# A change to a kernel

A Trainium2 kernel in raw Bass. Each change is traced through the code before it is run; then its result is given, and at the end why.

## The inputs

From the reference program:

~~~python
D_MODEL = 1024
BATCH = 1
SEQ = 512
DEPTH = 1
N_META = 16
CONV_WIDTH = 3
D_CONV = D_MODEL
CONV_GROUPS = 16
SB_HEAD_DIM = 64
SB_HEADS = 16
D_ATTN = SB_HEADS * SB_HEAD_DIM
N_BRANCH = 2
D_IN = 3 * D_CONV + 3 * D_ATTN + N_BRANCH * D_MODEL
D_FF = 2816
Q_BLOCK = 128
RMS_EPS = 1e-6
CHUNK = 64
SSM_WIDTH = 1024
SSM_GROUP = 16
SSM_GROUPS = SSM_WIDTH // SSM_GROUP
SSM_STATE = 64
DT_MIN = 1e-3
DT_MAX = 1e-1
MLA_HEADS = 16
QK_NOPE = 64
QK_ROPE = 32
V_HEAD = 64
Q_LORA = 256
KV_LORA = 256
MLA_WIDTH = MLA_HEADS * V_HEAD
ROPE_BASE = 10000.0
EPS = 1e-6
IN_SPLITS = (SSM_WIDTH, SSM_WIDTH, Q_LORA, KV_LORA, QK_ROPE, MLA_WIDTH, D_MODEL, D_MODEL)
IN_WIDTH = sum(IN_SPLITS)
_drawn_inputs = setup_inputs
def setup_inputs(seed=0):
    out = dict(first_inputs(seed))
    for name, value in second_inputs(seed + 1).items():
        if name != "x":
            out[name + "_2"] = value
    return out
def setup_inputs(seed=0):
    import zlib
    import numpy as np
    out = dict(_drawn_inputs(seed))
    spreads = {}
    factors = {'b_gate': 8.0,
     'b_ada_2': 6.686,
     'g_pre_2': 8.0,
     'ssm_log_dt_2': 34.12,
     'ssm_a_re_2': 64.0,
     'ssm_a_im_2': 24.296,
     'ssm_b_re_2': 36.664,
     'ssm_b_im_2': 37.4,
     'ssm_c_re_2': 35.4,
     'ssm_c_im_2': 37.784,
     'b_glu_2': 62.835,
     'g_q_norm_2': 8.0,
     'g_kv_norm_2': 8.0,
     'g_post_2': 50.31}
    for name, (base, spread) in spreads.items():
        noise = np.random.default_rng([zlib.crc32(name.encode()), seed]).standard_normal(out[name].shape)
        drawn = base * np.exp(spread * noise) if base else spread * noise
        out[name] = __import__('jax').numpy.asarray(drawn.astype(out[name].dtype))
    for name, factor in factors.items():
        out[name] = (out[name] * factor).astype(out[name].dtype)
    return out
~~~

## The kernel

This version passes the check below. Parts that the changes do not touch are left out, as marked.

~~~python
from contextlib import ExitStack
import concourse.bass as bass
from concourse import mybir
import numpy as np
F32 = mybir.dt.float32
F32R = mybir.dt.float32r
I32 = mybir.dt.int32
ALU = mybir.AluOpType
ACT = mybir.ActivationFunctionType
AX = mybir.AxisListType
P = 128
D = 1024
DT = D // P
META = 16
SEQ = 512
L1 = META + SEQ
HALF = L1 // 2
# ... lines 18 to 22 left out
FT = FF // P
# ... lines 24 to 59 left out
SCORE = 1440
# ... lines 61 to 66 left out
GROUPS, GP, NS = 64, 16, 64
SUB = 8
NC = SEQ // SUB
PAIRS = GROUPS // 2
PT_ = PAIRS // DT
GT = GROUPS // DT
LATT = 256 // P
# ... lines 74 to 135 left out
def build(nc, weights, cond, params, tokens, bmat, cmat, positions, out):
    ctx = ExitStack()
    with ctx:
        def sem(name):
            return ctx.enter_context(nc.semaphore(name))
# ... lines 141 to 147 left out
        U = [40960 + UNIT * k for k in range(9)]
# ... lines 149 to 174 left out
        M1 = M0 + 4 * SCORE + 5120
# ... lines 176 to 180 left out
        SQ = sb("SQ", [P, 2, L1], M1 + 12704)
        KS = [KS0, sb("KS1", [P, KPAD], M1 + 12704, F32R)]
        M2 = M1 + 16928
        IDENT = sb("IDENT", [P, P], M2)
        ONES = sb("ONES", [P, P], M2 + 512)
        STAGE = sb("STAGE", [P, 2, P], M2 + 1024)
        NTRI = sb("NTRI", [P, P], M2 + 2048, F32R)
        NONE = sb("NONE", [P, P], M2 + 2560, F32R)
        CR = sb("CR", [P, 16], M2 + 3072)
        CHL = sb("CHL", [P, DT, 2], M2 + 3136, F32R)
        MST = sb("MST", [48, P], M2 + 1024)
        NP = params.shape[1]
        RSTD = sb("RSTD", [P, 8], M2 + 3200)
        PRM = sb("PRM", [P, NP], M2 + 3360)
        M3 = -(-(M2 + 3360 + NP * 4) // 32) * 32
        MB = sb("MB", [P, 24], M3)
        GG = sb("GG", [P, 16], M3 + 96)
        LATER = sb("LATER", [P, 432], M1 + 8480)
        GH = sb("GH", [P, 432], M1 + 8480 + 1728, F32R)
# ... lines 200 to 208 left out
        US = sb("US", [P, GROUPS, NC], V[2])
# ... lines 210 to 222 left out
        assert V[8] + 24576 + 4096 <= M2
        GST = sb("GST", [P, S2], M3 + 160)
        SA1 = sb("SA1", [P, L1], M1 + 4224)
# ... lines 226 to 231 left out
        def places(start, end):
            at = [start]
            def place(name, shape, dt=F32):
                size = 4 * int(np.prod(shape[1:]))
                t = sb(name, shape, at[0], dt)
                at[0] += -(-size // 32) * 32
                assert at[0] <= end, name
                return t
            return place, at
        place, at5 = places(V[5], V[6])
        UT = place("UT", [P, 2, SUB, NC])
        tk0 = place("TK0", [P, GT, P])
        BT = place("BT", [P, 2, PT_ * P])
        BPR = place("BPR", [P, PT_, GP, SUB])
        BPI = place("BPI", [P, PT_, GP, SUB])
        TK = [tk0, sb("TK1", [P, GT, P], V[5])]
        tables_at = U[3] + 2 * FT * SEQ * 4
        assert tables_at + 4 * PAIRS * (4 * 8 + SUB + 1) == M1
        place, _ = places(tables_at, M1)
        WAR_ = place("WAR_", [P, PAIRS, 8])
        WAI = place("WAI", [P, PAIRS, 8])
        WBR = place("WBR", [P, PAIRS, 8])
        WBI = place("WBI", [P, PAIRS, 8])
        PWI = place("PWI", [P, PAIRS, SUB + 1])
        place, _ = places(M3 + 160 + 2048, 212800)
        PWR = place("PWR", [P, PAIRS, SUB + 1])
        MAG, COS, SIN, FR, FI = (place(f"PAR{i}", [P, PAIRS]) for i in range(5))
        place, _ = places(U[4], U[5])
        DTT, LRDT, THETA, TURNS, SINH, ABR, ABI, DEN, PT1, PT2, NUM = (place(f"SM{i}", [P, PAIRS]) for i in range(11))
        TS = place("TS", [P, 2, 4 * PAIRS])
        BM = place("BM", [P, 2, PAIRS, GP])
        C1 = place("C1", [P, PAIRS, GP])
        C2 = place("C2", [P, PAIRS, GP])
        BQ = [place(f"BQ{x}", [P, PAIRS, GP]) for x in range(2)]
        place, _ = places(U[5], U[3] + FT * SEQ * 4)
        RVR = place("RVR", [P, PAIRS, SUB])
        RVI = place("RVI", [P, PAIRS, SUB])
        BQR = [place(f"BQR{k}", [P, PT_, GP, SUB]) for k in range(2)]
        BQI = [place(f"BQI{k}", [P, PT_, GP, SUB]) for k in range(2)]
        BQ_ALIVE = (U[4] - U[3]) // (SEQ * 4)
        assert BQ_ALIVE == 8
        place, _ = places(M1 + 8480, M1 + 8480 + 4 * L1)
        TURN = [place(f"TURN{i}", [P, PAIRS]) for i in range(4)]
# ... lines 275 to 280 stand in the diff
        K1 = place("K1", [P, PT_, SUB + 1, GP])
        K2 = place("K2", [P, PT_, SUB + 1, GP])
# ... lines 283 to 307 stand in the diff
        LKH = place("LKH", [P, LATT * S2], F32R)
        LKL = place("LKL", [P, LATT * S2], F32R)
        place, at9 = places(V[5], V[6])
# ... lines 311 to 315 left out
        place, at10 = places(V[8], M2)
# ... lines 317 to 328 left out
        RC = place("RC", [P, 8])
        R2 = sb("R2", [P, S2], M2 + 1024)
# ... lines 331 to 338 stand in the diff
        Z = nc.alloc_psum_tensor("Z", [P, 1536], F32)
        ZT = nc.alloc_psum_tensor("ZT", [P, 512], F32)
        PTB = [Z[:, 1024:1536], ZT[:]]
        YP = Z[:, 1024:1536]
# ... lines 343 to 369 left out
        sq_done = sem("sq_done")
# ... lines 371 to 373 left out
        r_spread = sem("r_spread")
        xf_ready = sem("xf_ready")
        xh_ready = sem("xh_ready")
        xl_ready = sem("xl_ready")
# ... lines 378 to 426 left out
        pool_step = sem("pool_step")
        cm_landed = sem("cm_landed")
        nci_ready = sem("nci_ready")
        cq_ready = sem("cq_ready")
# ... lines 431 to 436 stand in the diff
        bp_landed = [sem(f"bp_landed{k}") for k in range(2)]
        dd_ready = sem("dd_ready")
# ... lines 439 to 443 left out
        s_ready = sem("s_ready")
        y_done = sem("y_done")
        tk_zeroed = sem("tk_zeroed")
# ... lines 447 to 453 stand in the diff
        up_done = sem("up_done")
        q_top = sem("q_top")
# ... lines 456 to 496 left out
        def _(sp):
# ... lines 498 to 520 left out
            def mix(m):
                for k, row in enumerate((2, 3, 6, 7, 4, 5, 8, 9)):
# ... lines 523 to 549 left out
            stream(N_UP + 8, N_U)
            for m in range(3):
                load_one(N_U + m)
# ... lines 553 to 563 stand in the diff
            def load_us(half):
                for k in range(2):
                    sp.wait_ge(u_stored[k], val(16 * (2 * half + 2)))
                g = slice(half * GROUPS // 2, (half + 1) * GROUPS // 2)
                src = u_dram.rearrange("(g p) j c -> (p j) g c", p=GP)
                sp.dma_start(US[:, g], src[:, g]).then_inc(us_landed[half], 16)
            for m in range(3, DT):
                load_one(N_U + m)
# ... lines 572 to 589 stand in the diff
                load_one(N_SSM + k)
                if k == 0:
                    load_us(0)
                store_u(4 + k)
            def load_kernel(m):
# ... lines 595 to 599 left out
                src = GS[:].rearrange("p (g n) -> p g n", g=GT)
                for j in range(SUB):
                    sp.dma_start(TK[m % 2][j::SUB, :, j * GP:], src[:, :, 0:P - j * GP]).then_inc(tk_landed, 16)
            load_kernel(0)
            load_us(1)
            for m in range(DT):
# ... lines 606 to 610 left out
                if m >= 1 and m + 2 < DT:
                    sp.wait_ge(y_done, m)
# ... lines 613 to 618 stand in the diff
            def store_gate(m):
                m = as_lin(m)
# ... lines 621 to 662 left out
        def _(pe):
            def job(n, t, xh, xl, ready=None, before=0, start=0, half=HALF):
# ... lines 665 to 669 left out
                for k in range(8):
                    w = slice(k * P, (k + 1) * P)
                    if ready is not None:
                        pe.wait_ge(ready, before + k + 1)
                    for i, (ws, xs) in enumerate(((WH, xh), (WH, xl), (WL, xh))):
                        for h in range(2):
                            a = k * L1 + start + h * half
                            mm = pe.matmul(o[:, 512 * h:512 * h + half], ws[:, s, w], xs[:, a:a + half],
                                           start=(k == 0 and i == 0), stop=(k == 7 and i == 2))
                mm.then_inc(job_done, 1)
            def real(n, t):
# ... lines 681 to 683 left out
                for k in range(8):
                    w = slice(k * P, (k + 1) * P)
                    for i, (ws, xs) in enumerate(((WH, XH), (WH, XL), (WL, XH))):
                        mm = pe.matmul(J[t % 2][:, 0:SEQ], ws[:, n % SPLIT, w], xs[:, k * L1 + META:(k + 1) * L1],
                                       start=(k == 0 and i == 0), stop=(k == 7 and i == 2))
                mm.then_inc(job_done, 1)
            def ada(n, width, first, last, before):
# ... lines 691 to 697 left out
                for k in range(tiles):
                    for i, ws in enumerate((WH, WL)):
                        mm = pe.matmul(ZT[0:2, 0:width], CHL[:, k0 + k], ws[:, s, k * width:(k + 1) * width],
# ... lines 701 to 704 left out
            def turn_mod():
                pe.wait_ge(mod_landed, 16)
                pe.transpose(ZT[:, 0:48], MST[:], IDENT[0:48, 0:48]).then_inc(mod_turned, 1)
# ... lines 708 to 722 left out
            def spread(e, width):
# ... lines 724 to 726 left out
                for b in range(n):
                    if width > SEQ:
                        half, at = b // 3, b % 3 * w
                        dst, first = o[:, half, at:at + w], at == 0
                    else:
                        dst, first = o[:, b * w:(b + 1) * w], b == 0
                    mm = pe.matmul(dst, RSTD[0:w, b:b + 1].to_broadcast([w, P]), IDENT[0:w, 0:w],
                                   start=first, stop=True, skip_group_check=True)
                mm.then_inc(r_spread, 1)
# ... lines 736 to 777 left out
            def values(h, t):
# ... lines 779 to 786 left out
                for kt, a, b, c in parts:
                    half = a // HALF
                    at = 512 * half - HALF * half
# ... lines 790 to 830 left out
            job(N_MIX, T_MIX + 1, XH, XL, xl_ready)
# ... lines 832 to 855 left out
            def up(i):
                first = i.reg is None and i.base == 0
                job(N_UP + 2 * i, T_UP + 2 * i, XH, XL, xl_ready if first else None, DT, start=LIVE, half=HALFK)
                real(N_UP + 2 * i + 1, T_UP + 2 * i + 1)
            repeat(pe, FT, 2, up)
            for m in range(DT):
                t = T_DOWN + m
                pe.wait_ge(read_out[slot(t)], nth(t))
                for k in range(FT):
                    b = FT * m + k
                    n, w = N_DOWN + b // 8, slice(b % 8 * P, (b % 8 + 1) * P)
# ... lines 867 to 870 left out
                    for i, (ws, xs) in enumerate(((WH, FH), (WH, FL), (WL, FH))):
                        mm = pe.matmul(J[t % 2][:, 0:SEQ], ws[:, n % SPLIT, w], xs[:, k * SEQ:(k + 1) * SEQ],
# ... lines 873 to 887 left out
            def job2(n, t, xh, xl, ready=None, before=0):
# ... lines 889 to 892 left out
                for k in range(8):
                    w = slice(k * P, (k + 1) * P)
                    if ready is not None:
                        pe.wait_ge(ready, before + k + 1)
                    for i, (ws, xs) in enumerate(((WH, xh), (WH, xl), (WL, xh))):
                        mm = pe.matmul(o[:, 0:S2], ws[:, s, w], xs[:, k * S2:(k + 1) * S2],
# ... lines 899 to 903 left out
            for m in range(DT - 1):
                job2(N_U + m, t_u(m), X2H, X2L, xl_ready if m == 0 else None, 2 * DT)
            def half_rows(x):
                return slice(64 * x, 64 * x + 64)
            def states_in(m):
# ... lines 909 to 911 left out
                for x, b in enumerate((BPR[m % 2], BPI[m % 2])):
                    for pr in range(PT_):
                        mm = pe.transpose(J[t % 2][:, 512 * x + P * pr:512 * x + P * (pr + 1)],
# ... lines 915 to 932 stand in the diff
                pe.wait_ge(us_landed[m // 4], 16)
                for g in range(GT):
                    pr, r = g // 2, half_rows(g % 2)
                    for x in range(2):
                        at = 512 * (m % 2) + PT_ * NC * x + NC * pr
                        mm = pe.matmul(Z[r, at:at + NC], BT[:, x, P * pr + 64 * (g % 2):P * pr + 64 * (g % 2) + 64],
                                       US[:, GT * m + g], start=True, stop=True, skip_group_check=True)
                mm.then_inc(b_done, 1)
            def turn_y(m):
# ... lines 942 to 944 left out
                for i in range(SUB):
                    for x in range(2):
                        r = half_rows(x)
                        mm = pe.matmul(ZT[r, NC * i:NC * (i + 1)], YT[r, i].rearrange("p a q -> p (a q)"), IDENT[r, r],
                                       start=True, stop=True, skip_group_check=True)
# ... lines 950 to 952 left out
            for m in range(DT):
# ... lines 954 to 961 left out
                for a in range(PT_):
                    for g in (a, a + PT_):
# ... lines 964 to 979 stand in the diff
                if k == 0:
                    turn_y(DT - 1)
# ... lines 982 to 988 left out
            pe.wait_ge(xl_ready, 3 * DT + LATT)
            def attend(m):
                n, t, h = N_ATT + 4 * m, T_ATT + 8 * m, 2 * m
                s = n % SPLIT
                def gate(j, first, last):
# ... lines 994 to 998 left out
                    for k in range(first, last):
                        w = slice(k * P, (k + 1) * P)
                        for i, (ws, xs) in enumerate(((WH, X2H), (WH, X2L), (WL, X2H))):
                            mm = pe.matmul(o, ws[:, (n + 2 + j) % SPLIT, w], xs[:, k * S2:(k + 1) * S2],
# ... lines 1003 to 1005 left out
                def up(j, turn, xh, xl):
                    pe.wait_ge(read_out[slot(turn)], nth(turn))
                    for k in range(LATT):
                        w = slice((LATT * j + k) * P, (LATT * j + k + 1) * P)
                        for i, (ws, xs) in enumerate(((WH, xh), (WH, xl), (WL, xh))):
                            mm = pe.matmul(J[turn % 2][:, 0:S2], ws[:, s, w], xs[:, k * S2:(k + 1) * S2],
# ... lines 1012 to 1017 left out
                if m.reg is None and m.base == 0:
                    pe.wait_ge(xl_ready, 3 * DT + 2 * LATT)
# ... lines 1020 to 1022 left out
                def score(u):
# ... lines 1024 to 1026 left out
                    for a, (qs, ks) in enumerate(((Q2H, K2H), (Q2H, K2L), (Q2L, K2H))):
                        mm = pe.matmul(Z[:, 512 * (u % 2):512 * (u % 2) + P * (i + 1)], qs[x][:, P * i:P * (i + 1)],
                                       ks[x][:, 0:P * (i + 1)], start=a == 0, stop=a == 2, skip_group_check=True)
                    mm.then_inc(s_done, 1)
                def turn_weights(u):
# ... lines 1032 to 1035 left out
                    for j in range(i + 1):
                        mm = pe.transpose(PTB[u % 2][:, P * j:P * (j + 1)], PB[:, u % 2, P * j:P * (j + 1)], IDENT[:])
                    mm.then_inc(pt_done, 1)
                def values2(x):
# ... lines 1040 to 1042 left out
                    for j in range(4):
                        for a, (vs, ps) in enumerate(((V2H, PTH), (V2H, PTL), (V2L, PTH))):
                            mm = pe.matmul(J[(t + 6 + x) % 2][:, P * j:S2], vs[:, P * j:P * (j + 1)],
                                           ps[:, j, P * j:], start=(j == 0 and a == 0), stop=(j == 3 and a == 2),
                                           skip_group_check=True)
# ... lines 1048 to 1058 left out
                for k in range(4):
                    mm = pe.transpose(J[(t + 4) % 2][:, P * k:P * (k + 1)], R2[:, P * k:P * (k + 1)], IDENT[:])
                mm.then_inc(v2_turned, 1)
                def z_m(first, last):
                    for k in range(first, last):
                        w = slice(k * P, (k + 1) * P)
                        for i, (ws, xs) in enumerate(((WH, X2H), (WH, X2L), (WL, X2H))):
                            mm = pe.matmul(J[(t + 5) % 2][:, 0:S2], ws[:, (n + 1) % SPLIT, w],
# ... lines 1067 to 1104 left out
        def _(act):
# ... lines 1106 to 1240 left out
            def gates(m):
                n = N_GATE + 4 * m
                first = m.base == 0 and m.reg is None
                for j, g in enumerate((CT, CV)):
# ... lines 1245 to 1268 left out
            for m in range(DT):
# ... lines 1270 to 1275 left out
                if m == 0:
                    act.activation(DTT[:], PRM[:, a_ldt:a_ldt + PAIRS], ACT.Exp).then_inc(trig_out, 1)
# ... lines 1278 to 1308 left out
                act.activation(FH[:, cols(i * SEQ, SEQ)], CT[:, 0:SEQ], ACT.Copy).then_inc(f_hi, 1)
            repeat(act, BQ_ALIVE, 2, up)
            act.wait_ge(bq_ready, DT)
            for k in range(2):
                act.wait_ge(bq_stored[k], 16 * DT)
            act.wait_ge(bb_stored, 32)
            repeat(act, FT - BQ_ALIVE, 2, lambda i: up(i + BQ_ALIVE))
            n = N_DOWN + SPLIT - 1
            for m in range(DT):
                t = T_DOWN + m
                while n < down_slots_after(m):
                    split_hi(n)
                    n += 1
                if m % 4 == 3:
                    act.wait_ge(job_done, val(N_DOWN + FT * (m + 1) // 8))
# ... lines 1324 to 1329 stand in the diff
                q = as_lin(q)
                act.wait_ge(sq_summed, val(q - 1))
# ... lines 1332 to 1343 left out
            def kernel_out(m):
# ... lines 1345 to 1353 left out
                act.activation(GS[:].rearrange("p (r x n) -> p x r n", x=2, n=P),
                               J[(t + 1) % 2][0:GP, :].rearrange("p (x r n) -> p x r n", x=2, n=P), ACT.Copy)\
# ... lines 1356 to 1370 left out
            for m in range(DT):
# ... lines 1372 to 1381 left out
                act.activation(YT[:].rearrange("p i a q -> p a i q"), YP.rearrange("p (a i q) -> p a i q", a=PT_, i=SUB),
# ... lines 1383 to 1394 left out
            for k in range(4):
# ... lines 1396 to 1405 left out
                dst = (LQH, LKH)[k // LATT]
                act.activation(dst[:, k % LATT * S2:(k % LATT + 1) * S2], [CT, VT][k % 2][:, 0:S2], ACT.Copy)\
# ... lines 1408 to 1514 left out
        def _(dve):
            def split_lo(n):
# ... lines 1517 to 1520 left out
                dve.tensor_tensor(WL[:, n % SPLIT, :], WR[:, n % RAW, :], WH[:, n % SPLIT, :].bitcast(F32),
                                  ALU.subtract).then_inc(w_lo, 1)
# ... lines 1523 to 1538 left out
            def rooted(e, width):
                dve.wait_ge(r_spread, val(e + 1))
# ... lines 1541 to 1543 left out
            def normed(src, g, e, r, count, start=0):
                def normed_lo(k):
                    s = slice(k * L1 + start, (k + 1) * L1)
                    dve.wait_ge(xh_ready, val(count * DT + k + 1))
                    low(XL[:, s], [CT, VT][k % 2][:, 0:L1 - start], XH[:, s]).then_inc(xl_ready, 1)
                for m in range(DT):
                    if m >= 2:
                        dve.wait_ge(xl_ready, val(count * DT + m - 1))
# ... lines 1552 to 1711 left out
            def link(ins):
                steps[0] += 1
                ins.then_inc(setup, 1)
                dve.wait_ge(setup, steps[0])
            def mul(o, x, y):
                link(dve.tensor_tensor(o, x, y, ALU.mult))
            def add(o, x, y, op=ALU.add):
                link(dve.tensor_tensor(o, x, y, op))
            def cmul(o_r, o_i, a_r, a_i, b_r, b_i, t1, t2):
                mul(t1, a_r, b_r)
                mul(t2, a_i, b_i)
                add(o_r, t1, t2, ALU.subtract)
                mul(t1, a_r, b_i)
                mul(t2, a_i, b_r)
                add(o_i, t1, t2)
# ... lines 1727 to 1733 left out
            def parameters(part):
# ... lines 1735 to 1740 left out
                if part == 2:
# ... lines 1742 to 1750 left out
                    link(dve.tensor_scalar(NUM[:], ABR[:], 1.0, None, ALU.subtract))
                if part == 3:
# ... lines 1753 to 1758 left out
                    add(FI[:], PT1[:], PT2[:], ALU.subtract)
# ... lines 1760 to 1764 left out
                if part in (4, 5):
                    for k in ((1, 2), (4,))[part - 4]:
                        w = [P, PAIRS, k]
                        t1_, t2_ = (TS[:, x, 0:PAIRS * k].rearrange("p (a b) -> p a b", b=k) for x in range(2))
                        cmul(PWR[:, :, k + 1:2 * k + 1], PWI[:, :, k + 1:2 * k + 1],
                             PWR[:, :, k:k + 1].to_broadcast(w), PWI[:, :, k:k + 1].to_broadcast(w),
# ... lines 1771 to 1785 left out
            def add_normed(f, stride, g, r, count, start):
                for m in range(DT):
                    s = slice(m * L1 + start, (m + 1) * L1)
# ... lines 1789 to 1841 left out
            def low2(m):
                dve.wait_ge(xh_ready, val(2 * DT + m + 1))
                s = slice(m * S2, (m + 1) * S2)
                dve.scalar_tensor_tensor(out=X2L[:, s], in0=[CT, VT][m % 2][:, 0:S2], scalar=MB[:, m:m + 1],
                                         in1=X2H[:, s].bitcast(F32), op0=ALU.add, op1=ALU.subtract).then_inc(xl_ready, 1)
            for x in range(2):
                dve.wait_ge(cq_stored[x], 16 * DT)
            for m in range(DT):
                if m >= 2:
                    dve.wait_ge(xl_ready, val(2 * DT + m - 1))
                dve.scalar_tensor_tensor(out=[CT, VT][m % 2][:, 0:S2], in0=r, scalar=GG[:, m:m + 1],
                                         in1=H[:, m * L1 + META:(m + 1) * L1],
                                         op0=ALU.mult, op1=ALU.mult).then_inc(xf_ready, 1)
                if m:
                    low2(m - 1)
# ... lines 1857 to 1871 stand in the diff
                mul(V1[:], br, wc)
                mul(V2[:], bi, ws)
                add(VR[:], V1[:], V2[:])
                mul(V1[:], bi, wc)
                mul(V2[:], br, ws)
                add(VI[:], V1[:], V2[:], ALU.subtract)
                flat = [x[:].rearrange("p a c -> p (a c)") for x in (MT, VR, VI, V1, V2)]
                link(dve.tensor_tensor_scan(flat[3], flat[0], flat[1], 0.0, ALU.mult, ALU.add))
                link(dve.tensor_tensor_scan(flat[4], flat[0], flat[2], 0.0, ALU.mult, ALU.add))
                if positive(m - 1):
# ... lines 1882 to 1891 stand in the diff
                    split_lo(N_U + 3 + m)
                dve.wait_ge(ut_copied, val(m + 1))
# ... lines 1894 to 1901 stand in the diff
                                          PRM[r, a_d:a_d + GROUPS].unsqueeze(2).to_broadcast(w),
                                          ALU.mult).then_inc(dd_ready, 1)
# ... lines 1904 to 1921 left out
            def low_lat(k):
                dve.wait_ge(xh_ready, val(3 * DT + k + 1))
                s = slice(k % LATT * S2, (k % LATT + 1) * S2)
                low((LQL, LKL)[k // LATT][:, s], [CT, VT][k % 2][:, 0:S2], (LQH, LKH)[k // LATT][:, s]).then_inc(xl_ready, 1)
            def latent(first, r):
                for k in range(first, first + LATT):
                    if k >= 2:
                        dve.wait_ge(xl_ready, val(3 * DT + k - 1))
# ... lines 1930 to 2070 left out
            for m in range(DT):
                s = slice(m * S2, (m + 1) * S2)
# ... lines 2073 to 2076 left out
        def _(pool):
            pool.memset(STAGE[:], 1.0).then_inc(zeroed_pool, 1)
            pool.memset(IDENT[:], 1.0).then_inc(zeroed_pool, 1)
# ... lines 2080 to 2083 left out
            pool.affine_select(out=IDENT[:], in_=IDENT[:], compare_op=ALU.is_equal, fill=0.0,
# ... lines 2085 to 2108 left out
            def link(ins):
                steps[0] += 1
                ins.then_inc(pool_step, 1)
                pool.wait_ge(pool_step, steps[0])
            def tt(o, x, y, op=ALU.mult):
                return pool.tensor_tensor(o, x, y, op)
            gather_squares(Q_MIX, SA1, KEPT)
            pool.wait_ge(pow_ready, 1)
            def turned(o_r, o_i, a_r, a_i, b_r, b_i, t1, t2):
                link(tt(t1, a_r, b_r))
                link(tt(t2, a_i, b_i))
                link(tt(o_r, t1, t2, ALU.subtract))
                link(tt(t1, a_r, b_i))
                link(tt(t2, a_i, b_r))
                link(tt(o_i, t1, t2, ALU.add))
            pool.wait_ge(mat_landed, 16)
            wide = [P, PAIRS, GP]
            turned(BQ[0][:], BQ[1][:], FR[:].unsqueeze(2).to_broadcast(wide), FI[:].unsqueeze(2).to_broadcast(wide),
                   BM[:, 0], BM[:, 1], C1[:], C2[:])
            for j in range(SUB):
# ... lines 2129 to 2135 stand in the diff
                rr, ri = (x[:, ps].unsqueeze(2).to_broadcast(w) for x in (RVR, RVI))
                bbr, bbi = (x[:, ps].unsqueeze(3).to_broadcast(w) for x in BQ)
                k1, k2 = (x[:].rearrange("p a q -> p (a q)").rearrange("p (a q j) -> p a q j", a=PT_, q=GP)
# ... lines 2139 to 2141 left out
                link(tt(k1, bbr, rr))
                link(tt(k2, bbi, ri))
                link(tt(BQR[m % 2][:], k1, k2, ALU.subtract))
                pool.dma_start(bp_dram[m, 0], BQR[m % 2][:].rearrange("p a q j -> p (a q j)")).then_inc(bq_stored[m % 2], 16)
                link(tt(k1, bbr, ri))
                link(tt(k2, bbi, rr))
                tt(BQI[m % 2][:], k1, k2, ALU.add).then_inc(bq_ready, 1)
# ... lines 2149 to 2153 left out
            for _ in range(3):
                link(tt(m8, m8, m8))
# ... lines 2156 to 2161 left out
            for number, (wr, wi) in ((3, (WBR, WBI)), (6, (WAR_, WAI))):
                link(pool.memset(wr[:, :, 0:1], 1.0))
                link(pool.memset(wi[:, :, 0:1], 0.0))
                for k in (1, 2, 4):
                    w = [P, PAIRS, k]
                    t1_, t2_ = (TUW[:, x, 0:PAIRS * k].rearrange("p (a b) -> p a b", b=k) for x in range(2))
                    ur, ui = turns[1 + number % 2]
                    turned(wr[:, :, k:2 * k], wi[:, :, k:2 * k],
                           ur.unsqueeze(2).to_broadcast(w), ui.unsqueeze(2).to_broadcast(w),
                           wr[:, :, 0:k], wi[:, :, 0:k], t1_, t2_)
                    if number < 8:
# ... lines 2173 to 2178 stand in the diff
            pool.wait_ge(nci_ready, 1)
            def outputs(m):
                ps = slice(PT_ * m, PT_ * (m + 1))
                w = [P, PT_, SUB + 1, GP]
                pr, pi = (x[:, ps].unsqueeze(3).to_broadcast(w) for x in (PWR, PWI))
                cr, nci = CM[:, 0, ps].unsqueeze(2).to_broadcast(w), NCI[:, ps].unsqueeze(2).to_broadcast(w)
# ... lines 2185 to 2201 stand in the diff
                if m < DT - 1:
                    gather_one(Q_FFN, m, SA1, SEQ)
# ... lines 2204 to 2231 left out
def interleave(*ws):
    return np.concatenate([w[:, None] for w in ws], axis=1)
INV_FREQ = np.tile(np.power(np.float32(10000.0), -np.arange(0, ROPE, 2, dtype=np.float32) / np.float32(ROPE)), 8)
SIGN = np.concatenate([np.full(64, 0.5), np.tile(np.repeat([-1.0, 1.0], 16), 2)]).astype(np.float32)
def kernel(**inputs):
# ... lines 2237 to 2275 left out
    vectors = [
# ... lines 2277 to 2282 left out
        ("ssm_d", np.tile(a["ssm_d_2"].reshape(GROUPS, GP), (1, SUB))),
        ("inv_freq", INV_FREQ), ("sign", SIGN),
    ]
    params, at = [], 0
    for name, vec in vectors:
        params.append(tiles(vec))
        PARAM[name] = at
        at += params[-1].shape[1]
# ... lines 2291 to 2307 left out
~~~

## The check

Each version is built for the chip and then run in the instruction-level simulator with its race detector on. The run must end, and the outputs must be finite and agree with the reference within bounds. A version can fail by a data race, a semaphore race, a deadlock, NaN or inf, wrong values, a read of memory that it has not written, or a refusal by the build. The simulator fills memory that was never written with NaN and refuses most reads of bytes that still belong to an earlier tile. The race detector takes semaphore waits and drains, with what follows from them, as order. Queue order serves between TensorE's matmuls and transposes, except in the row-tile case below; on another engine it does not order a compute instruction's write after an earlier compute instruction's read, whatever the distance. It also counts as data races, when nothing orders them, two engines on one PSUM bank and 32-partition quadrant, reads included; two matmuls from different row tiles of one tiling mode into one bank and quadrant; and two Pool instructions in which different Q7 cores both read or both write the same 16 partitions, the cores being counted from each operand's start partition. A wait on an engine's compute instruction covers its earlier compute instructions. Most reads of SBUF or PSUM bytes last written under another tensor's name are refused, padding included.

## Change 1, to the kernel above

~~~diff
--- before.py
+++ after.py
@@ -275,6 +275,11 @@
         TU1 = place("TU1", [P, PAIRS])
         TU2 = place("TU2", [P, PAIRS])
         TUW = place("TUW", [P, 2, 4 * PAIRS])
+        place, _ = places(M1 + 12704, M2)
+        WQC = place("WQC", [P, PT_, 8, 8])
+        WQS = place("WQS", [P, PT_, 8, 8])
+        WK1 = place("WK1", [P, PT_, 8, 8])
+        WK2 = place("WK2", [P, PT_, 8, 8])
         place, _ = places(U[1], U[2])
         CM = place("CM", [P, 2, PAIRS, GP])
         NCI = place("NCI", [P, PAIRS, GP])
@@ -283,25 +288,22 @@
         CQR = place("CQR", [P, PT_, SUB + 1, GP])
         CQI = place("CQI", [P, PT_, SUB + 1, GP])
         place, at6 = places(V[6], tables_at)
-        BBR = place("BBR", [P, PAIRS, GP])
-        BBI = place("BBI", [P, PAIRS, GP])
+        BBS = place("BBS", [P, GROUPS, GP])
         YT = place("YT", [P, SUB, PT_, GP])
         DD = place("DD", [P, GROUPS, GP])
-        CPR = [place(f"CPR{k}", [P, PT_, SUB + 1, GP]) for k in range(3)]
-        CPI = [place(f"CPI{k}", [P, PT_, SUB + 1, GP]) for k in range(3)]
+        CPS = [place(f"CPS{k}", [P, GT, SUB + 1, GP]) for k in range(3)]
         GS = place("GS", [GP, GT * P])
         BPR = [BPR, place("BPR1", [P, PT_, GP, SUB])]
         BPI = [BPI, place("BPI1", [P, PT_, GP, SUB])]
         place, at7 = places(M1, M2)
-        WC = place("WC", [P, PT_, 8, 8])
-        WS = place("WS", [P, PT_, 8, 8])
+        WC = [place(f"WC{k}", [P, PT_, 8, 8]) for k in range(2)]
+        WS = [place(f"WS{k}", [P, PT_, 8, 8]) for k in range(2)]
         VR = place("VR", [P, PT_, NC])
         VI = place("VI", [P, PT_, NC])
         V1 = place("V1", [P, PT_, NC])
         V2 = place("V2", [P, PT_, NC])
         MT = place("MT", [P, PT_, NC])
-        SR = [place(f"SR{k}", [P, PT_, NC + 1]) for k in range(2)]
-        SI = [place(f"SI{k}", [P, PT_, NC + 1]) for k in range(2)]
+        SS = [place(f"SS{k}", [P, GT, NC + 1]) for k in range(2)]
         place, at8 = places(V[2], V[3])
         LQH = place("LQH", [P, LATT * S2], F32R)
         LQL = place("LQL", [P, LATT * S2], F32R)
@@ -331,8 +333,9 @@
         mod_dram = nc.dram_tensor("mod_dram", (2, 24 * P), F32).ap()
         u_dram = nc.dram_tensor("u_dram", (D, SUB, NC), F32).ap()
         res_dram = nc.dram_tensor("res_dram", (P, DT, S2), F32).ap()
-        cp_dram = nc.dram_tensor("cp_dram", (DT, 2, P, PT_ * (SUB + 1) * GP), F32).ap()
-        bb_dram = nc.dram_tensor("bb_dram", (2, P, PAIRS * GP), F32).ap()
+        cp_dram = nc.dram_tensor("cp_dram", (DT, 2, P // 2, PT_, 2, (SUB + 1) * GP), F32).ap()
+        bb_dram = nc.dram_tensor("bb_dram", (2, P // 2, PAIRS, 2, GP), F32).ap()
+        wt_dram = nc.dram_tensor("wt_dram", (DT, 2, P, PT_ * NC), F32).ap()
         bp_dram = nc.dram_tensor("bp_dram", (DT, 2, P, PT_ * SUB * GP), F32).ap()
         gate_dram = nc.dram_tensor("gate_dram", (DT, P, S2), F32).ap()
         J = [nc.alloc_psum_tensor(f"J{s}", [P, 1024], F32) for s in range(2)]
@@ -431,6 +434,9 @@
         cq_stored = [sem(f"cq_stored{x}") for x in range(2)]
         cp_landed = [sem(f"cp_landed{k}") for k in range(3)]
         bq_ready = sem("bq_ready")
+        wq_ready = sem("wq_ready")
+        wq_stored = [sem(f"wq_stored{x}") for x in range(2)]
+        wt_landed = [sem(f"wt_landed{k}") for k in range(2)]
         bb_stored = sem("bb_stored")
         bb_landed = sem("bb_landed")
         bq_stored = [sem(f"bq_stored{k}") for k in range(2)]
@@ -447,7 +453,6 @@
         tables_ready = sem("tables_ready")
         ygelu = sem("ygelu")
         yt_turned = sem("yt_turned")
-        y_half = sem("y_half")
         yg_ready = sem("yg_ready")
         pos_landed = sem("pos_landed")
         pattern = sem("pattern")
@@ -553,11 +558,14 @@
             sp.wait_ge(h_ready, 2 * DT)
             sp.dma_start(res_dram, H[:].rearrange("p (m t) -> p m t", m=DT)[:, :, META:]).then_inc(res_saved, 16)
             def load_cp(m):
-                for x, dst in enumerate((CPR[m % 3], CPI[m % 3])):
-                    sp.dma_start(dst[:].rearrange("p a i q -> p (a i q)"), cp_dram[m, x]).then_inc(cp_landed[m % 3], 16)
+                sp.dma_start(CPS[m % 3][:].rearrange("p g i q -> p (g i q)"),
+                             cp_dram[m].rearrange("x n a e f -> (x n) (a e f)")).then_inc(cp_landed[m % 3], 16)
             def load_bp(m):
                 for x, dst in enumerate((BPR[m % 2], BPI[m % 2])):
                     sp.dma_start(dst[:].rearrange("p a q j -> p (a q j)"), bp_dram[m, x]).then_inc(bp_landed[m % 2], 16)
+            def load_turns(m):
+                for x, dst in enumerate((WC[m % 2], WS[m % 2])):
+                    sp.dma_start(dst[:].rearrange("p a b c -> p (a b c)"), wt_dram[m, x]).then_inc(wt_landed[m % 2], 16)
             def store_u(m):
                 sp.wait_ge(ut_copied, val(m + 1))
                 sp.dma_start(u_dram[m * P:(m + 1) * P], UT[:, m % 2]).then_inc(u_stored[m % 2], 16)
@@ -572,18 +580,23 @@
                 if m >= 4:
                     store_u(m - 4)
                 if m == 4:
-                    sp.wait_ge(bb_stored, 32)
-                    for x, dst in enumerate((BBR, BBI)):
-                        sp.dma_start(dst[:].rearrange("p a q -> p (a q)"), bb_dram[x]).then_inc(bb_landed, 16)
+                    sp.wait_ge(bb_stored, 64)
+                    sp.dma_start(BBS[:].rearrange("p g q -> p (g q)"),
+                                 bb_dram.rearrange("x n a e q -> (x n) (a e q)")).then_inc(bb_landed, 16)
                 if m in (5, 6):
                     sp.wait_ge(bq_stored[0], 16 * DT)
                     sp.wait_ge(bq_stored[1], 16 * DT)
-                    sp.wait_ge(cq_stored[0], 16 * DT)
-                    sp.wait_ge(cq_stored[1], 16 * DT)
+                    sp.wait_ge(cq_stored[0], 32 * DT)
+                    sp.wait_ge(cq_stored[1], 32 * DT)
                     load_bp(m - 5)
                     load_cp(m - 5)
                 if m == 7:
                     load_cp(2)
+                    sp.wait_ge(wq_stored[0], 16 * DT)
+                    sp.wait_ge(wq_stored[1], 16 * DT)
+                    sp.wait_ge(xl_ready, 3 * DT)
+                    load_turns(0)
+                    load_turns(1)
             sp.wait_ge(res_saved, 16)
             sp.wait_ge(xl_ready, 3 * DT)
             for k in range(4):
@@ -613,6 +626,9 @@
                     load_cp(m + 2)
                 if m + 1 < DT:
                     load_kernel(m + 1)
+                if m + 2 < DT:
+                    sp.wait_ge(s_ready, m + 1)
+                    load_turns(m + 2)
             for n in range(N_SSM + 4 + DT, N_ATT):
                 load_one(n)
             sp.dma_start(POSI[:], positions.partition_broadcast(P)).then_inc(pos_landed, 16)
@@ -915,18 +931,16 @@
                                           b[:, pr].rearrange("p q j -> p (q j)"), IDENT[:])
                 mm.then_inc(bt_turned, 1)
                 pe.wait_ge(read_out[slot(t + 1)], nth(t + 1))
-                pe.wait_ge(cp_landed[m % 3], 32 * (m // 3 + 1))
+                pe.wait_ge(cp_landed[m % 3], 16 * (m // 3 + 1))
                 if m == 0:
                     pe.wait_ge(dd_ready, 2)
-                    pe.wait_ge(bb_landed, 32)
+                    pe.wait_ge(bb_landed, 16)
                 for g in range(GT):
-                    pr, r = g // 2, half_rows(g % 2)
-                    for x, (bb, cp) in enumerate(((BBR, CPR[m % 3]), (BBI, CPI[m % 3]))):
-                        at = 512 * (g % 2) + P * (g // 2)
-                        mm = pe.matmul(J[(t + 1) % 2][0:GP, at:at + P], bb[r, PT_ * m + pr],
-                                       cp[r, pr, 0:SUB].rearrange("p i q -> p (i q)"),
-                                       start=x == 0, stop=False, skip_group_check=True)
-                    mm = pe.matmul(J[(t + 1) % 2][0:GP, at:at + GP], IDENT[r, r.start:r.start + GP], DD[r, GT * m + g],
+                    at = 512 * (g % 2) + P * (g // 2)
+                    pe.matmul(J[(t + 1) % 2][0:GP, at:at + P], BBS[:, GT * m + g],
+                              CPS[m % 3][:, g, 0:SUB].rearrange("p i q -> p (i q)"),
+                              start=True, stop=False, skip_group_check=True)
+                    mm = pe.matmul(J[(t + 1) % 2][0:GP, at:at + GP], IDENT[:, 0:GP], DD[:, GT * m + g],
                                    start=False, stop=True, skip_group_check=True)
                 mm.then_inc(g_done, 1)
                 pe.wait_ge(read_out[slot(t)], nth(t) + 1)
@@ -964,16 +978,11 @@
                         pe.matmul(YP[half_rows(g // PT_), P * a:P * (a + 1)], US[:, GT * m + g], TK[m % 2][:, g],
                                   start=a == 0, stop=False, skip_group_check=True)
                 pe.wait_ge(s_ready, val(m + 1))
-                for odd in range(2):
-                    for x, (cp, st) in enumerate(((CPR[m % 3], SR[m % 2]), (CPI[m % 3], SI[m % 2]))):
-                        for g in (odd, PT_ + 1 - odd, odd + 2, PT_ + 3 - odd):
-                            pr, r, at = g // 2, half_rows(g % 2), P * (g % PT_)
-                            mm = pe.matmul(YP[half_rows(g // PT_), at:at + P], st[r, pr, 0:NC],
-                                           cp[r, pr, 1:SUB + 1].rearrange("p i q -> p (i q)"),
-                                           start=False, stop=x == 1, skip_group_check=True)
-                    if odd == 0:
-                        mm.then_inc(y_half, 1)
-                        pe.wait_ge(y_half, m + 1)
+                for a in range(PT_):
+                    for g in (a, a + PT_):
+                        mm = pe.matmul(YP[half_rows(g // PT_), P * a:P * (a + 1)], SS[m % 2][:, g, 0:NC],
+                                       CPS[m % 3][:, g, 1:SUB + 1].rearrange("p i q -> p (i q)"),
+                                       start=False, stop=True, skip_group_check=True)
                 mm.then_inc(y_done, 1)
             for k in range(4):
                 job2(N_LAT + k, T_LAT + k, X2H, X2L)
@@ -1324,6 +1333,9 @@
                 else:
                     act.wait_ge(down_done, val(m + 1 - m // 4))
                 act.activation(F2[:, m * SEQ:(m + 1) * SEQ], J[t % 2][:, 0:SEQ], ACT.Copy)
+                if m == 0:
+                    for x in range(2):
+                        act.wait_ge(wq_stored[x], 16 * DT)
                 square(Q_FFN + m, halves(J[t % 2][:, 0:SEQ]), HALFS)
             root(3, SEQ)
             def square2(q, src):
@@ -1857,15 +1869,14 @@
             low2(DT - 1)
             split_lo(N_U + 3)
             split_lo(N_U + 4)
+            def half_rows(x):
+                return slice(64 * x, 64 * x + 64)
             def states(m):
                 ps = slice(PT_ * m, PT_ * (m + 1))
-                w4 = [P, PT_, 8, 8]
-                cmul(WC[:], WS[:], WAR_[:, ps].unsqueeze(3).to_broadcast(w4), WAI[:, ps].unsqueeze(3).to_broadcast(w4),
-                     WBR[:, ps].unsqueeze(2).to_broadcast(w4), WBI[:, ps].unsqueeze(2).to_broadcast(w4),
-                     VR[:].rearrange("p a (b c) -> p a b c", b=8), VI[:].rearrange("p a (b c) -> p a b c", b=8))
                 link(dve.tensor_copy(MT[:], MAG[:, ps].unsqueeze(2).to_broadcast([P, PT_, NC])))
                 link(dve.memset(MT[:, :, 0:1], 0.0))
-                wc, ws = (x[:].rearrange("p a b c -> p a (b c)") for x in (WC, WS))
+                wc, ws = (x[m % 2][:].rearrange("p a b c -> p a (b c)") for x in (WC, WS))
+                dve.wait_ge(wt_landed[m % 2], 32 * (m // 2 + 1))
                 dve.wait_ge(b_done, val(m + 1))
                 br, bi = (Z[:, 512 * (m % 2) + PT_ * NC * x:512 * (m % 2) + PT_ * NC * (x + 1)]
                           .rearrange("p (a c) -> p a c", a=PT_) for x in range(2))
@@ -1882,10 +1893,13 @@
                     dve.wait_ge(y_done, val(m - 1))
                 mul(VR[:], V1[:], wc)
                 mul(VI[:], V2[:], ws)
-                add(SR[m % 2][:, :, 1:], VR[:], VI[:], ALU.subtract)
+                for e in range(2):
+                    add(SS[m % 2][0:64, e::2, 1:], VR[half_rows(e)], VI[half_rows(e)], ALU.subtract)
                 mul(VR[:], V1[:], ws)
                 mul(VI[:], V2[:], wc)
-                dve.tensor_tensor(SI[m % 2][:, :, 1:], VR[:], VI[:], ALU.add).then_inc(s_ready, 1)
+                add(SS[m % 2][64:P, 0::2, 1:], VR[half_rows(0)], VI[half_rows(0)])
+                dve.tensor_tensor(SS[m % 2][64:P, 1::2, 1:], VR[half_rows(1)], VI[half_rows(1)], ALU.add)\
+                   .then_inc(s_ready, 1)
                 dve.wait_ge(s_ready, m + 1)
             for m in range(DT):
                 if m >= 2:
@@ -1894,8 +1908,7 @@
                 dve.nop().then_inc(read_out[t_u(m) % 2], 1)
                 if m == 1:
                     for k in range(2):
-                        link(dve.memset(SR[k][:, :, 0:1], 0.0))
-                        link(dve.memset(SI[k][:, :, 0:1], 0.0))
+                        link(dve.memset(SS[k][:, :, 0:1], 0.0))
                     for x in range(2):
                         r, w = slice(64 * x, 64 * x + 64), [64, GROUPS, GP]
                         dve.tensor_tensor(DD[r], IDENT[r, 64 * x:64 * x + GP].unsqueeze(1).to_broadcast(w),
@@ -2129,7 +2142,8 @@
                 pool.tensor_copy(RVR[:, :, j], PWR[:, :, SUB - 1 - j])
                 link(pool.tensor_copy(RVI[:, :, j], PWI[:, :, SUB - 1 - j]))
             for x in range(2):
-                pool.dma_start(bb_dram[x], BQ[x][:].rearrange("p a q -> p (a q)")).then_inc(bb_stored, 16)
+                for e in range(2):
+                    pool.dma_start(bb_dram[x, :, :, e], BQ[x][64 * e:64 * e + 64]).then_inc(bb_stored, 16)
             def inputs(m):
                 ps = slice(PT_ * m, PT_ * (m + 1))
                 w = [P, PT_, GP, SUB]
@@ -2173,6 +2187,27 @@
                         square_turn(number)
                     number += 1
             pool.nop().then_inc(tables_ready, 1)
+            def chunk_turns(m):
+                ps = slice(PT_ * m, PT_ * (m + 1))
+                w4 = [P, PT_, 8, 8]
+                ar, ai = (x[:, ps].unsqueeze(3).to_broadcast(w4) for x in (WAR_, WAI))
+                br, bi = (x[:, ps].unsqueeze(2).to_broadcast(w4) for x in (WBR, WBI))
+                link(tt(WK1[:], ar, br))
+                link(tt(WK2[:], ai, bi))
+                if m:
+                    pool.wait_ge(wq_stored[0], 16 * m)
+                tt(WQC[:], WK1[:], WK2[:], ALU.subtract).then_inc(wq_ready, 1)
+                pool.wait_ge(wq_ready, 2 * m + 1)
+                pool.dma_start(wt_dram[m, 0], WQC[:].rearrange("p a b c -> p (a b c)")).then_inc(wq_stored[0], 16)
+                link(tt(WK1[:], ar, bi))
+                link(tt(WK2[:], ai, br))
+                if m:
+                    pool.wait_ge(wq_stored[1], 16 * m)
+                tt(WQS[:], WK1[:], WK2[:], ALU.add).then_inc(wq_ready, 1)
+                pool.wait_ge(wq_ready, 2 * m + 2)
+                pool.dma_start(wt_dram[m, 1], WQS[:].rearrange("p a b c -> p (a b c)")).then_inc(wq_stored[1], 16)
+            for m in range(DT):
+                chunk_turns(m)
             pool.wait_ge(job_done, N_DOWN)
             pool.dma_start(CM[:], cmat).then_inc(cm_landed, 16)
             pool.wait_ge(cm_landed, 16)
@@ -2185,17 +2220,21 @@
                 link(tt(K1[:], cr, pr))
                 link(tt(K2[:], nci, pi))
                 if m:
-                    pool.wait_ge(cq_stored[0], 16 * m)
+                    pool.wait_ge(cq_stored[0], 32 * m)
                 tt(CQR[:], K1[:], K2[:], ALU.add).then_inc(cq_ready, 1)
                 pool.wait_ge(cq_ready, 2 * m + 1)
-                pool.dma_start(cp_dram[m, 0], CQR[:].rearrange("p a i q -> p (a i q)")).then_inc(cq_stored[0], 16)
+                for e in range(2):
+                    pool.dma_start(cp_dram[m, 0, :, :, e], CQR[64 * e:64 * e + 64].rearrange("p a i q -> p a (i q)"))\
+                        .then_inc(cq_stored[0], 16)
                 link(tt(K1[:], nci, pr))
                 link(tt(K2[:], cr, pi))
                 if m:
-                    pool.wait_ge(cq_stored[1], 16 * m)
+                    pool.wait_ge(cq_stored[1], 32 * m)
                 tt(CQI[:], K1[:], K2[:], ALU.subtract).then_inc(cq_ready, 1)
                 pool.wait_ge(cq_ready, 2 * m + 2)
-                pool.dma_start(cp_dram[m, 1], CQI[:].rearrange("p a i q -> p (a i q)")).then_inc(cq_stored[1], 16)
+                for e in range(2):
+                    pool.dma_start(cp_dram[m, 1, :, :, e], CQI[64 * e:64 * e + 64].rearrange("p a i q -> p a (i q)"))\
+                        .then_inc(cq_stored[1], 16)
             outputs(0)
             for m in range(1, DT):
                 outputs(m)
~~~

### Trace

1. The diff, hunk by hunk.
   - New WQC, WQS, WK1, WK2 at M1+12704..M2.
   - BBR/BBI become BBS; six CPR/CPI become three CPS. WC and WS are doubled; SR/SI become SS.
   - cp_dram and bb_dram are reshaped; wt_dram is new.
   - Semaphores wq_ready, wq_stored, wt_landed are added; y_half is removed.
   - SP: load_cp is one DMA; load_turns is new; bb_stored is awaited at 64, cq_stored at 32*DT; load_turns(0), (1) and (m+2) are added.
   - PE: kernel and output matmuls contract over 128 rows.
   - ACT: a wq_stored wait at F2 trip 0.
   - DVE: states() reads loaded turns and writes SS halves; SS column 0 is cleared.
   - Pool: bb stores are split by half (four DMAs); chunk_turns is new; cq stores are split.

2. Does the new scratch fit? PT_ = 4, so each WQ tile is 4*64*4 = 1024 bytes; four take 4096 of the 4224 up to M2 = M1+16928. In place at7: 4*1024 for WC/WS, 5*1024 for VR..MT, 2*2080 for SS, 13376 of 16928. BBS is 4096, as BBR+BBI were; a CPS is 4608, as a CPR+CPI pair was. All fit.

3. WQ lies on SQ and KS1. Pool finishes `gather_squares(Q_MIX, SA1, KEPT)` before the tables, with `link` waits between, so its reads precede its own WQ writes. On the far side, ACT waits for both wq_stored at 128 before `square(Q_FFN + m...` at m = 0. That covers the DMA reads, and the WK reads through the Pool waits before those DMAs. chunk_turns awaits only Pool's own counts, so no cycle arises there.

4. chunk_turns counts. Trip 0: wq_ready 1, then 2. Trip 3: wait wq_stored at 48 before rewriting, wq_ready 7 and 8. Trip 7: 15 and 16; wq_stored ends at 128. WK1 is rewritten only after the wq_ready wait that covers its reader. The arithmetic ar*br-ai*bi, ar*bi+ai*br is the removed cmul's.

5. Turn loads. load_turns(0) and (1) follow `sp.wait_ge(xl_ready, 3 * DT)`, the wait SP meets right after the loop anyway. The last low2 has then read CT/VT, and it waited for ACT's xh_ready. Each load adds 32; states(m) waits for 32*(m//2+1): 32 at m = 0, 64 at m = 2, 128 at m = 7. load_turns(2) follows s_ready 1, so the two loads on one semaphore do not overlap. At trip 5 it waits for s_ready 6; states(5) needs b_done and turns issued at trip 3, so SP is not blocked by its own later work in the printed lines.

6. The state layout. VR rows 64e.. of pair a go to `SS[m % 2][0:64, e::2, 1:]`, so group 2a+e. The imaginary part goes to rows 64..127. Both inputs start in one quadrant; for e = 1 the output starts in another. The Trainium skill's VectorE page treats input and output start quadrants separately in its held model and states the two-input hang only for differing inputs, so this is not that hang. Column 0 is cleared over all rows, so `0:NC` is written before PE reads it.

7. The matmuls. cp_dram[m,x,n,a,e,f] is read as (x n) by (a e f), giving the same row and group order as SS and BBS. Real and imaginary sums merge into one K = 128 product. IDENT[:, 0:GP] picks DD rows 0..15, which hold ssm_d per channel since the vector is tiled over 128; the other rows meet zeros. Every operand now spans all rows, so removing y_half leaves no row-tile pair. In YP, start is still only at a == 0 of the first product in each quadrant set.

8. cq_stored: two DMAs per trip and part, waited at 32*m before CQR is rewritten, which is everything issued so far; SP waits 32*8 = 256, the total. Each wait asks for all increments issued. Closed.

9. bb_stored: does every waiter follow the new count? Pool now runs x in 0,1 and e in 0,1, each `.then_inc(bb_stored, 16)`: the total is 64, from four DMAs issued with no wait between. SP waits for 64. The diff does not touch ACT's line between the two up repeats: `act.wait_ge(bb_stored, 32)`. That was the full total of two DMAs; now it is half of four.

10. What that wait protects. BQ is placed in U[4]: 11*128 + 1024 + 4096 + 2*2048 = 10624 bytes in, so BQ[0] spans 10624..12672 and BQ[1] 12672..14720. After the wait, ACT's `act.activation(FH[:, cols(i * SEQ, SEQ)]...` runs for i = 8 upward, 2048 bytes each. BQ_ALIVE = 8 is the trip at which FH reaches U[4], so trips near 13 to 15 write over BQ.

11. Does another wait stand in? ACT also waits for bq_ready at DT and bq_stored at 16*DT. Those count later Pool work and later DMAs on the same queue. The Trainium skill's DMA page says DMAs through the same queue do not complete in order: engines finish independently, and only the full count means that all data landed. bq_ready shows that Pool issued the bb DMAs, not that they read BQ. No printed wait on ACT's path asks for 64; SP's wait comes later, in the U loads.

12. So 32, taken alone, can be met by any two of the four DMAs, or by parts of all four. The same page gives this hazard for DMAs in flight sharing one semaphore with an intermediate wait. The consequence is an unordered FH write against a DMA's read of BQ, but the wait itself, likely ambiguous, comes before that write is reached.

13. Forecast. Spaces, layout, turn tables and the other counts hold. The likely fault is the stale 32 on bb_stored: a wait that different increments may meet, met before the FH write that could also be reported as a data race. Some doubt remains: the stores are issued long before ACT arrives, so values would likely come out right, and the verdict rests on the detector's treatment of Pool's DMAs.

Verdict before the run: it fails with a semaphore race (chance of passing: 20 in 100).

### Result

The version failed with a data race.

~~~text
RaceCondition: Single-core race (core 0)
WRITE(WK1_176) without proper synchronization with prior op READ(SQ_82) which is PE instruction #5611, but this WRITE is only synchronized with PE instructions through #5494.
Prior Instruction I-3423 :  PE Matmult wait:S[sq_done]>=24 out=[dt.float32@Z_set+1024:[[1536, 86], [1, 1]]] in=[dt.float32@ONES_85_set:[[128, 128], [1, 1]], dt.float32@SQ_82_set+528:[[1056, 128], [1, 86]]] start_tensor_calc=False stop_tensor_calc=True tile_size=(128, 128) tile_position=(0, 0) 
Current Instruction I-12154 :  PL TensorTensor out=[dt.float32@WK1_176_set:[[256, 128], [1, 256]]] in=[dt.float32@WAR__133_set:[[256, 128], [1, 32], [0, 8]], dt.float32@WBR_135_set:[[256, 128], [8, 4], [0, 8], [1, 8]]] op=AluOpType.mult  update:S[pool_step]++1
~~~

## Trying a fix

The message names Pool's first WK1 write, I-12154, against PE's read #5611 of SQ, I-3423, which waits for sq_done at 24; Pool's order with PE reaches only #5494. SQ starts at M1+12704 and its second slot 2112 bytes later. WK1 covers bytes 2048 to 3071 of the same area, so it meets that slot. Change 1 placed it there. Step 3 counts Pool's own reads and ACT's later writes, but not PE's sums of squares, here likely those of the norm before the FFN. Pool must wait until PE has read them. The printed job_done wait at N_DOWN comes after the up jobs, which need that norm, and so covers the read; it only stands too late. Two stale totals remain: ACT's bb_stored 32 of 64, found in step 9, and DVE's cq_stored 16 * DT of 32 * DT.

~~~diff
--- before.py
+++ after.py
@@ -1321,5 +1321,5 @@
             for k in range(2):
                 act.wait_ge(bq_stored[k], 16 * DT)
-            act.wait_ge(bb_stored, 32)
+            act.wait_ge(bb_stored, 64)
             repeat(act, FT - BQ_ALIVE, 2, lambda i: up(i + BQ_ALIVE))
             n = N_DOWN + SPLIT - 1
@@ -1858,5 +1858,5 @@
                                          in1=X2H[:, s].bitcast(F32), op0=ALU.add, op1=ALU.subtract).then_inc(xl_ready, 1)
             for x in range(2):
-                dve.wait_ge(cq_stored[x], 16 * DT)
+                dve.wait_ge(cq_stored[x], 32 * DT)
             for m in range(DT):
                 if m >= 2:
@@ -2207,7 +2207,7 @@
                 pool.wait_ge(wq_ready, 2 * m + 2)
                 pool.dma_start(wt_dram[m, 1], WQS[:].rearrange("p a b c -> p (a b c)")).then_inc(wq_stored[1], 16)
+            pool.wait_ge(job_done, N_DOWN)
             for m in range(DT):
                 chunk_turns(m)
-            pool.wait_ge(job_done, N_DOWN)
             pool.dma_start(CM[:], cmat).then_inc(cm_landed, 16)
             pool.wait_ge(cm_landed, 16)
~~~

PE reaches job_done N_DOWN only after the sums that feed the up jobs, so every WQ and WK write then follows them. ACT's wq_stored wait stands at F2, after its last up trip, and chunk_turns needs nothing from F2, so no cycle appears. The other two waits now ask for 4 * 16 = 64 and 2 * 16 * 8 = 256, the full totals. The main risk is a left-out line that waits for an old count or uses the reshaped memory. Chance of passing: 77 in 100.

The patched version passed the check.

The run confirms that with the three hunks together nothing is reported; the patched version was not run on a chip, and no run tested the two count hunks alone. The moved wait cures the race but asks for more than the read: Pool's turns now wait for all up jobs, which gives up that overlap. Which norm the read serves was guessed from left-out lines. A wait on `sq_summed` before `chunk_turns` would likely do too.

## Why change 1 failed

Engines run in parallel, and only semaphores order them: that is in the Trainium skill's architecture page. `link` orders Pool against itself alone. Before the change, DVE computed the turns in `states` into WC and WS, and no printed Pool scratch lay on SQ at this point.

The hazard exists on a chip, since nothing orders the write.

The trace in hindsight. Step 3 went wrong. It took `gather_squares(Q_MIX, SA1, KEPT)` as the last use of SQ and asked only whether Pool's own reads were over. The `act.wait_ge(sq_summed, val(q - 1))` line hints that another engine sums the squares, and the new code before `chunk_turns` adds no wait on PE. ACT's `wq_stored` wait guards only the later reuse.

Step 8 is also false: it said that each wait asks for all increments, but `dve.wait_ge(cq_stored[x], 16 * DT)` stood in the printed DVE code and asked for 128 of 256. Step 13's "Spaces" and "the other counts hold" repeat the errors of steps 3 and 8. Step 6's remark on e = 1 holds for the real half only: in the imaginary half it is e = 0 whose output starts in another quadrant than its inputs, which changes nothing in its conclusion.

Steps 9 and 10 rightly found the stale `bb_stored` count and the buffer that it guards, but it was not what the run reported. Steps 11 and 12 go too far in holding that ACT's FH write is unordered against the DMAs' reads of BQ. Within one ring a later packet's write comes after an earlier packet's read, so ACT's full `bq_stored` waits may cover those reads on the rings that the DMAs share. The count of 32 is still not the full total of 64. The patched version has neither stale count. What either would do alone is not run.

To carry over. When new scratch is laid over an older buffer, list that buffer's earlier readers and writers on every engine and find what orders the new write after each, by a wait of its own or by a chain of waits. When the increments of a semaphore change, check every engine that waits on it.
